# A change to a kernel

A Trainium2 kernel in raw Bass. Each change is traced through the code before it is run; then its result is given, and at the end why.

## The inputs

From the reference program:

~~~python
D_MODEL = 1024
BATCH = 1
SEQ = 256
DEPTH = 1
DEC_BATCH = 8
DEC_SEQ = 4
PAST_LEN = 2048
PAGE_SIZE = 128
N_META = 16
CHUNK = 64
EPS = 1e-6
H_A = 8
DK_A = 128
DV_A = 128
CONV_W = 4
CONV_CH = 2 * H_A * DK_A + H_A * DV_A
H_B = 4
DK_B = 128
DV_B = 256
GATE_RANK = 16
GATE_TAU = 16.0
N_GROUPS = 4
EXPERTS_PER_GROUP = 8
N_EXPERTS = N_GROUPS * EXPERTS_PER_GROUP
TOP_K_FINE = 2
D_FF_E = 256
COL_SIZES = (CONV_CH, H_A * DV_A, H_A, H_A, H_B * DK_B, H_B * DK_B, H_B * DV_B, H_B * DV_B, GATE_RANK, D_MODEL, D_MODEL)
IN_COLS = sum(COL_SIZES)
kernel_name = 'hybrid_gdn_gla_hmoe_step'
F32 = jnp.float32
_drawn_inputs = setup_inputs
def setup_inputs(seed: int = 0) -> dict:
    key = jax.random.key(seed)
    ks = jax.random.split(key, 32)
    def nrm(i, shape, scale):
        return jax.random.normal(ks[i], shape, F32) * scale
    dt = jnp.exp(jax.random.uniform(ks[10], (DEPTH, H_A), F32, minval=float(np.log(1e-3)), maxval=float(np.log(1e-1))))
    return {
        'x_prompt': nrm(0, (BATCH, SEQ, D_MODEL), 1.0),
        'x_sample': nrm(1, (DEC_BATCH, DEC_SEQ, D_MODEL), 1.0),
        'state_delta': nrm(2, (DEPTH, DEC_BATCH, H_A, DK_A, DV_A), 0.1),
        'state_conv': nrm(3, (DEPTH, DEC_BATCH, CONV_W - 1, CONV_CH), 1.0),
        'state_gla': nrm(4, (DEPTH, DEC_BATCH, H_B, DK_B, DV_B), 0.5),
        'meta_tokens': nrm(5, (N_META, D_MODEL), 1.0),
        'norm_mix': 1.0 + nrm(6, (DEPTH, D_MODEL), 0.02),
        'w_in': nrm(7, (DEPTH, D_MODEL, IN_COLS), D_MODEL ** -0.5),
        'conv_w': nrm(8, (DEPTH, CONV_W, CONV_CH), CONV_W ** -0.5),
        'a_log': jnp.log(jax.random.uniform(ks[9], (DEPTH, H_A), F32, minval=1.0, maxval=16.0)),
        'dt_bias': dt + jnp.log(-jnp.expm1(-dt)),
        'norm_a': 1.0 + nrm(11, (DEPTH, DV_A), 0.02),
        'gla_gate_up': nrm(12, (DEPTH, GATE_RANK, H_B * DK_B), GATE_RANK ** -0.5),
        'gla_gate_bias': nrm(13, (DEPTH, H_B * DK_B), 0.1),
        'norm_b': 1.0 + nrm(14, (DEPTH, DV_B), 0.02),
        'w_proj_a': nrm(15, (DEPTH, H_A * DV_A, D_MODEL), (H_A * DV_A) ** -0.5),
        'w_proj_b': nrm(16, (DEPTH, H_B * DV_B, D_MODEL), (H_B * DV_B) ** -0.5),
        'w_out': nrm(17, (DEPTH, D_MODEL, D_MODEL), D_MODEL ** -0.5),
        'norm_ffn': 1.0 + nrm(18, (DEPTH, D_MODEL), 0.02),
        'router_group_w': nrm(19, (DEPTH, D_MODEL, N_GROUPS), D_MODEL ** -0.5),
        'router_group_b': nrm(20, (DEPTH, N_GROUPS), 0.01),
        'router_expert_w': nrm(21, (DEPTH, D_MODEL, N_EXPERTS), D_MODEL ** -0.5),
        'router_expert_b': nrm(22, (DEPTH, N_EXPERTS), 0.01),
        'expert_w_gate': nrm(23, (DEPTH, N_EXPERTS, D_MODEL, D_FF_E), D_MODEL ** -0.5),
        'expert_w_up': nrm(24, (DEPTH, N_EXPERTS, D_MODEL, D_FF_E), D_MODEL ** -0.5),
        'expert_w_down': nrm(25, (DEPTH, N_EXPERTS, D_FF_E, D_MODEL), D_FF_E ** -0.5),
        'norm_final': 1.0 + nrm(26, (D_MODEL,), 0.02),
    }
def setup_inputs(seed=0):
    import zlib
    import numpy as np
    out = dict(_drawn_inputs(seed))
    spreads = {}
    factors = {'norm_a': 14.441,
     'norm_b': 10.637,
     'router_group_b': 8.0,
     'router_expert_b': 12.597,
     'norm_final': 7.806,
     'norm_ffn': 5.454}
    for name, (base, spread) in spreads.items():
        noise = np.random.default_rng([zlib.crc32(name.encode()), seed]).standard_normal(out[name].shape)
        drawn = base * np.exp(spread * noise) if base else spread * noise
        out[name] = jnp.asarray(drawn.astype(out[name].dtype))
    for name, factor in factors.items():
        out[name] = (out[name] * factor).astype(out[name].dtype)
    return out
~~~

## The kernel

This version passes the check below. Parts that the changes do not touch are left out, as marked.

~~~python
from contextlib import ExitStack
import numpy as np
import concourse.bass as bass
from concourse import mybir
F32 = mybir.dt.float32
F32R = mybir.dt.float32r
I32 = mybir.dt.int32
ALU = mybir.AluOpType
ACT = mybir.ActivationFunctionType
AX = mybir.AxisListType
D = 1024
KB = D // 128
META, SEQ = 16, 256
TP = META + SEQ
NB, TS = 8, 4
NT = TP + NB * TS
L = (128, 128, NT - 256)
T0 = (0, 128, 256)
TAIL = TP - 256
# ... lines 20 to 30 left out
ESLOTS = 18
# ... lines 32 to 56 left out
def bc_last(ap, n):
    k = len(ap.shape)
    return ap.unsqueeze(k).to_broadcast([*ap.shape, n])
# ... lines 60 to 68 left out
class Core:
    def __init__(self, nc, ctx, i_, o_):
        self.nc, self.ctx, self.i_, self.o_ = nc, ctx, i_, o_
# ... lines 72 to 82 left out
        self.ident, self.U, self.SL, self.SU, self.BLK = (m[:, k, :] for k in range(5))
# ... lines 84 to 90 left out
        self.ones = sb("ones", [128, 128])
# ... lines 92 to 94 left out
        self.at = 0
# ... lines 96 to 114 left out
        self.psum = [ctx.enter_context(nc.psum_tensor(f"ps{k}", [128, 512], F32)) for k in range(8)]
# ... lines 116 to 118 left out
        self.unit_done = ctx.enter_context(nc.semaphore("unit_done"))
# ... lines 120 to 139 left out
    def carve(self, off, n, *dims):
        assert off + n <= self.AR, (off, n)
        return self.shaped(self.arena[:, off:off + n], dims)
# ... lines 143 to 150 left out
    def carve_r(self, off, n, *dims):
        assert off + n <= self.AR, (off, n)
        return self.rounded("arena", off, n, *dims)
# ... lines 154 to 157 left out
    def load_w(self, sp, n):
        if n >= SLOTS:
            sp.wait_ge(self.unit_done, units(n - SLOTS + 1))
# ... lines 161 to 167 left out
    def exp_slot(self, m):
        kind, at = EXP_HOME[m % ESLOTS]
# ... lines 170 to 174 left out
    def load_half_down(self, sp, m, half):
        w = self.i_["expert_w_down"][0][m - 2 * NE]
        c = slice(512 * half, 512 * half + 512)
        sp.dma_start(self.shaped(self.exp_slot(m), (2, D))[:, :, c], w.rearrange("(p j) c -> p j c", p=128)[:, :, c]).then_inc(
# ... lines 179 to 186 left out
    def load_x(self, sp, X, signal):
        xp = self.i_["x_prompt"]
        sp.dma_start(X[0:META, 0, :], self.i_["meta_tokens"][:, :]).then_inc(signal, 16)
        sp.dma_start(X[META:128, 0, :], xp[0, 0:112, :]).then_inc(signal, 16)
        sp.dma_start(X[:, 1, :], xp[0, 112:240, :]).then_inc(signal, 16)
        sp.dma_start(X[0:TAIL, 2, :], xp[0, 240:256, :]).then_inc(signal, 16)
        sp.dma_start(X[TAIL:L[2], 2, :], self.i_["x_sample"].rearrange("b t d -> (b t) d")).then_inc(signal, 16)
    def high_part(self, act, n, HI, home=None):
        self.arrived(act, n)
        if n >= 3 and home is None:
            act.wait_ge(self.unit_done, units(n - 2))
        self.nc.scalar.activation(HI[n % 3] if home is None else home, self.ring[:, n % SLOTS, :], ACT.Copy).then_inc(self.w_hi, 1)
    def low_part(self, eng, on, n, HI, home=None):
# ... lines 200 to 202 left out
        on.tensor_tensor(self.LOW[:, n % SLOTS, :], self.ring[:, n % SLOTS, :], HI[n % 3] if home is None else home, ALU.subtract).then_inc(self.w_lo, 1)
    def arrived(self, pe, n):
        pe.wait_ge(self.ring_in[n % SLOTS], 16 * (n // SLOTS + 1))
    def block_of_slot(self, pe, n, q, b, HI, xh=None, xl=None):
# ... lines 207 to 214 left out
        ins.then_inc(self.unit_done, 1)
    def first_block(self, pe, HI, arriving):
# ... lines 217 to 225 left out
        ins.then_inc(self.unit_done, 1)
# ... lines 227 to 232 left out
def front(k):
    nc, i_, o_ = k.nc, k.i_, k.o_
    ident, U, SL, SU, BLK, PAIR, GR = k.ident, k.U, k.SL, k.SU, k.BLK, k.PAIR, k.GR
    U3, SL3, SU3, R03, ones, seg, masks = k.U3, k.SL3, k.SU3, k.R03, k.ones, k.seg, k.masks
    hH, hL, oaT, psum, unit_done, w_in, lrT = k.hH, k.hL, k.oaT, k.psum, k.unit_done, k.w_in, k.lrT
    epsc, ss, rstd, nm, nf, cw, na, nb, sm, t1, t2 = k.epsc, k.ss, k.rstd, k.nm, k.nf, k.cw, k.na, k.nb, k.sm, k.t1, k.t2
    beta, nbeg, gg, kw, egl, egl3, gm3, hrow, hbc, rbias = k.beta, k.nbeg, k.gg, k.kw, k.egl, k.egl3, k.gm3, k.hrow, k.hbc, k.rbias
    KT = k.carve(0, HA * NT, HA, NT)
    Kd = k.carve(2432, 3072, 3, 8, 128)
    V = k.carve(5504, 3072, 3, 8, 128)
    X = k.carve(A1, 3072, 3, D)
    XN = k.carve(A1 + 3072, 3072, 3, D)
# ... lines 245 to 248 left out
    smT = k.carve(23424, NT)
    HI = [k.carve_r(21376, SW), k.carve_r(A1 + 9216, SW), k.carve_r(11480, SW)]
    XC = k.carve(A1, 3 * XW, 3, XW)
# ... lines 252 to 259 stand in the diff
    RS, RSP = k.carve(14136, NT), k.carve_r(13528, NT)
    HIST = [k.psum[4][:, 24 * b:24 * b + 24] if b < 21 else k.psum[3][:, 304 + 24 * (b - 21):328 + 24 * (b - 21)] for b in range(NCB)]
    s = named(nc, "front", """x0_in x1_in x2_in nm_in ws_in par_in late_in sc_in ident_ready mask_ready row_ready spread_ready rstd_ready xn_ready xT_done hH_ready xT_evac
        wsh_ready ws_ready small_done smT_ready small_ready
        hist_done hist_ready conv_ready conv_silu last_ready last_done last_evac sq_ready sqh_ready sql_ready ssum_done rs_ready rsh_ready rsl_ready rb_done
# ... lines 265 to 270 left out
    def _(sp):
        xp = i_["x_prompt"]
        sp.dma_start(X[0:META, 0, :], i_["meta_tokens"][:, :]).then_inc(s["x0_in"], 16)
        sp.dma_start(X[META:128, 0, :], xp[0, 0:112, :]).then_inc(s["x0_in"], 16)
        sp.dma_start(X[:, 1, :], xp[0, 112:240, :]).then_inc(s["x1_in"], 16)
        sp.dma_start(X[0:TAIL, 2, :], xp[0, 240:256, :]).then_inc(s["x2_in"], 16)
        sp.dma_start(X[TAIL:L[2], 2, :], i_["x_sample"].rearrange("b t d -> (b t) d")).then_inc(s["x2_in"], 16)
        sp.dma_start(nm, i_["norm_mix"][0].rearrange("(p j) -> p j", j=KB)).then_inc(s["nm_in"], 16)
        k.load_w(sp, 0)
        sp.dma_start(SC[0:24, :], i_["state_conv"][0].rearrange("b r c -> (b r) c")).then_inc(s["sc_in"], 16)
# ... lines 281 to 283 left out
        sp.dma_start(CWR[0:CW * NCB, :], i_["conv_w"][0].rearrange("i (b c) -> (i b) c", c=128)).then_inc(s["par_in"], 16)
        sp.dma_start(hrow[0:1, 0:8], i_["a_log"]).then_inc(s["par_in"], 16)
        sp.dma_start(hrow[0:1, 8:16], i_["dt_bias"]).then_inc(s["par_in"], 16)
# ... lines 287 to 289 left out
        sp.dma_start(na, i_["norm_a"][0].rearrange("(p a) -> p a", a=1)).then_inc(s["late_in"], 16)
        for a in range(2):
            sp.dma_start(nb[:, a:a + 1], i_["norm_b"][0, 128 * a:128 * a + 128].rearrange("(p a) -> p a", a=1)).then_inc(s["late_in"], 16)
        sp.dma_start(nf, i_["norm_ffn"][0].rearrange("(p j) -> p j", j=KB)).then_inc(s["late_in"], 16)
        sp.dma_start(rbias[:, 0:4], i_["router_group_b"][0].partition_broadcast(128)).then_inc(s["late_in"], 16)
        sp.dma_start(rbias[:, 4:36], i_["router_expert_b"][0].partition_broadcast(128)).then_inc(s["late_in"], 16)
# ... lines 296 to 300 left out
    def _(pl):
# ... lines 302 to 335 left out
        for r, m in ((1, 8), (2, 64), (3, 32), (4, 16)):
            v = GR[:, r, :].rearrange("p (a h b) -> p a h b", h=2, b=m)
            for h, src in ((0, SL), (1, U)):
                half = src.rearrange("p (a h b) -> p a h b", h=2, b=m)
                if r == 1 and h == 0:
                    link(nc.gpsimd.tensor_scalar(v[:, :, h, :], half[:, :, h, :], -1.0, None, ALU.mult))
                else:
                    link(nc.gpsimd.tensor_copy(v[:, :, h, :], half[:, :, h, :]))
# ... lines 344 to 368 left out
        for b in range(NCB):
            pl.wait_ge(s["hist_ready"], b + 1)
            x = XC[:, b % 3, :]
            nc.gpsimd.tensor_copy(LAST[:, b, 0:3], x[:, TP:TP + 3])
            nc.gpsimd.tensor_copy(LAST[:, b, 3:27].rearrange("p (a r) -> p a r", r=3),
                            x[:, XS:].rearrange("p (a r) -> p a r", r=TS + 3)[:, :, TS:]).then_inc(s["last_ready"], 1)
# ... lines 375 to 388 stand in the diff
        link = Chain(act, s["act_c"])
        act.preload_act_table_set(LN_EXP)
        act.wait_ge(s["ident_ready"], 1)
        for c in range(3):
            l = L[c]
            act.wait_ge(s[f"x{c}_in"], (32, 16, 32)[c])
            link(nc.scalar.activation(XN[0:l, c, :], X[0:l, c, :], ACT.Square, accum_out=ss[0:l, c:c + 1]))
            link(nc.scalar.activation(ss[0:l, c:c + 1], ss[0:l, c:c + 1], ACT.Ln, scale=1.0 / D, bias=epsc[0:l, :]))
# ... lines 397 to 406 left out
        for r in range(3):
            nc.scalar.activation(XC[:, r, 0:3], ones[:, 0:3], ACT.Copy, scale=0.0)
# ... lines 409 to 443 left out
        def silu(b):
            act.wait_ge(s["conv_ready"], b + 1)
            src = CV[:, b % 2, :]
            if b < 16:
                dst = (oaT if b < 8 else KT)[:, b % 8, :]
            else:
                if b >= 18:
                    act.wait_ge(s["vT_done"], b - 17)
                dst = VT[:, b % 2, :]
            nc.scalar.activation(dst[:, 0:TP], src[:, 0:TP], ACT.Silu)
            nc.scalar.activation(dst[:, TP:].rearrange("p (a r) -> p a r", r=TS),
# ... lines 455 to 463 stand in the diff
            if b == 0:
                act.wait_ge(s["hist_done"], 1)
            act.wait_ge(unit_done, b + 1)
# ... lines 467 to 486 left out
            if b == 20:
                act.wait_ge(s["ssum_done"], 16)
# ... lines 489 to 504 left out
    def _(dve):
# ... lines 506 to 511 left out
        for j in range(KB):
            dve.wait_ge(s["hH_ready"], j + 1)
            nc.vector.scalar_tensor_tensor(hL[:, j, :], psum[TB[j % 4]][:, 0:NT], nm[:, j:j + 1], hH[:, j, :],
                                           ALU.mult, ALU.subtract).then_inc(s["xT_evac"], 1)
        k.low_part(dve, nc.vector, 0, HI)
        dve.wait_ge(s["wsh_ready"], 1)
        nc.vector.tensor_tensor(WSL, wsm, WSH, ALU.subtract).then_inc(s["ws_ready"], 1)
# ... lines 519 to 549 left out
        for b in range(NCB):
            if b == 22:
                dve.wait_ge(s["rsh_ready"], 1)
                nc.vector.tensor_tensor(RSP[32:48, :], RS[32:48, :], RSP[32:48, :], ALU.subtract).then_inc(s["rsl_ready"], 1)
# ... lines 554 to 585 left out
    def _(pe):
        mm = nc.tensor.matmul
# ... lines 588 to 590 left out
        for _ in range(WARM):
# ... lines 592 to 604 left out
        def parameters():
            pe.wait_ge(s["xT_evac"], KB)
            pe.wait_ge(s["par_in"], 48)
            tr(psum[6][:, 0:CW * NCB], CWR[0:CW * NCB, :], CW * NCB).then_inc(s["par_done"], 1)
            mm(psum[6][:, 96:112], ones[0:1, :], hrow[0:1, :], start=True, stop=True).then_inc(s["par_done"], 1)
# ... lines 610 to 620 left out
        def decays():
# ... lines 622 to 624 left out
            for c in range(3):
# ... lines 626 to 629 left out
                if c < 2:
                    ins = mm(p[:, 16:24], ones[:, :], gg[:, c, :], start=True, stop=True)
                else:
                    ins = mm(psum[7][:, 96:168], ones[0:l, :], gm3[0:l, :, :].rearrange("p a b -> p (a b)"), start=True, stop=True)
                ins.then_inc(s["gsum_done"], 1)
        def square_sum(i):
            if i == 0:
# ... lines 637 to 644 stand in the diff
                pe.wait_ge(s["vT_evac"], h - 1)
            for c in range(3):
                ins = tr(psum[6 + h % 2][0:L[c], 128 * c:128 * c + 128], VT[:, h % 2, T0[c]:T0[c] + L[c]], 128)
# ... lines 648 to 657 left out
        for b in range(NCB):
# ... lines 659 to 664 left out
            if b == 0:
                parameters()
            if b == 1:
# ... lines 668 to 675 stand in the diff
                turn_v(b - 19)
            if b >= 21:
                turn_last(b - 21)
        def turn_k(h):
            pe.wait_ge(s["qk_ready"], h + 1)
            if h >= 2:
                pe.wait_ge(s["kT_evac"], h - 1)
# ... lines 683 to 703 stand in the diff
            if i in (8, 10, 12):
                turn_last(i // 2 - 1)
            if i == 6:
# ... lines 707 to 712 stand in the diff
def delta(k):
    core = k
    nc, i_, o_ = k.nc, k.i_, k.o_
    ident, U, SL, SU, BLK, PAIR = k.ident, k.U, k.SL, k.SU, k.BLK, k.PAIR
    U3, SL3, SU3, ones, PLACE, ROWS = k.U3, k.SL3, k.SU3, k.ones, k.PLACE, k.ROWS
    psum, unit_done, oaT, bank4, beta, nbeg, gg, egl, egl3 = k.psum, k.unit_done, k.oaT, k.bank4, k.beta, k.nbeg, k.gg, k.egl, k.egl3
    KT = k.carve(0, HA * NT, HA, NT)
# ... lines 720 to 737 left out
    S = k.carve(A1 + 15360, 1024, 8, 128)
# ... lines 739 to 746 left out
    def _(sp):
        for h in range(8):
            if h == 0:
                sp.wait_ge(k.stored, STORED_FRONT)
            sp.dma_start(sample_state(h), i_["state_delta"][0, :, h].rearrange("b k v -> k b v")).then_inc(s["sa_in"], 16)
        for hh in range(2):
            sp.wait_ge(s["p9_done"], 5 + hh)
            for x in range(2):
                for g in range(4):
                    at = TAIL + TS * (4 * x + g)
                    sp.dma_start(KR[hh][x][32 * g:32 * g + TS, :, :], Kd[at:at + TS, 2, 4 * hh:4 * hh + 4, :]).then_inc(s[f"kr{hh}_in"], 16)
# ... lines 758 to 763 left out
    def _(pl):
        for c in range(3):
# ... lines 766 to 782 left out
            for hh in range(2):
# ... lines 784 to 791 left out
                nc.gpsimd.tensor_tensor(w[bY][0:l, :, 0:l], bc_mid(ident[0:l, 0:l], 4), w[bB0][0:l, :, 0:l],
                                  ALU.subtract).then_inc(s["y1_ready"], 1)
# ... lines 794 to 815 left out
    def _(act):
# ... lines 817 to 887 left out
    def _(dve):
# ... lines 889 to 981 left out
    def _(pe):
        mm = nc.tensor.matmul
# ... lines 984 to 1171 left out
def gla(k):
    nc, i_, o_ = k.nc, k.i_, k.o_
    ident, U, SL, SL3, U3, R03, GR = k.ident, k.U, k.SL, k.SL3, k.U3, k.R03, k.GR
    PLACE, hH, hL, psum, bank4, unit_done, lrT, oaT = k.PLACE, k.hH, k.hL, k.psum, k.bank4, k.unit_done, k.lrT, k.oaT
# ... lines 1176 to 1183 left out
    S = k.carve(13696, 1024, HB, 256)
# ... lines 1185 to 1187 left out
    SQ, RS = ([k.carve(18816 + 608 * n + NT * p, NT) for p in range(2)] for n in range(2))
# ... lines 1189 to 1205 left out
    def _(sp):
# ... lines 1207 to 1223 left out
        for x in range(2):
            for g in range(4):
                to, at = slice(32 * g, 32 * g + TS), TAIL + TS * (4 * x + g)
# ... lines 1227 to 1234 left out
    def _(pl):
# ... lines 1236 to 1240 left out
            nc.gpsimd.tensor_tensor(SQ[h % 2], oaT[:, h, :], oaT[:, h, :], ALU.mult).then_inc(s["sq_ready"], 1)
# ... lines 1242 to 1253 left out
    def _(act):
# ... lines 1255 to 1329 left out
    def _(dve):
# ... lines 1331 to 1407 left out
    def _(pe):
        mm = nc.tensor.matmul
# ... lines 1410 to 1556 left out
X_AT = 17696
EXT = 4384
EXP_HOME = ([("ring", r) for r in range(4)] + [("arena", EXT + 3 * SW), ("arena", EXT + 4 * SW)]
            + [("ring", 4), ("arena", X_AT + 3072), ("arena", X_AT + 3072 + SW), ("ring", 5), ("arena", EXT), ("ring", 6), ("arena", EXT + SW)]
            + [("ring", 7), ("arena", EXT + 2 * SW), ("last", 1), ("arena", EXT + 5 * SW), ("last", 0)])
class RouteTiles:
    def __init__(self, k):
        mk = k.plain("masks", 8 * 128, 1664)
        at = [0]
# ... lines 1566 to 1574 left out
        self.sums = [take(3) for _ in range(14)]
        self.by4 = [take(12, 3, 4) for _ in range(4)]
        self.by8 = [take(24, 3, 8) for _ in range(6)]
def merge(k):
    nc, i_, o_ = k.nc, k.i_, k.o_
    oaT, ones, psum, unit_done, epsc, nb = k.oaT, k.ones, k.psum, k.unit_done, k.epsc, k.nb
    obT = k.carve(0, 8 * NT, 8, NT)
    X, XN, WR = k.routing()
    ss, rstd, nf, hT, ident, rbias = k.ss, k.rstd, k.nf, k.hT, k.ident, k.rbias
    MG_AT = X_AT - 8 * NT
    LASTH = k.carve_r(EXT + 2 * SW, SW)
    SQX = k.oaT.rearrange("p j t -> p (j t)")[:, 0:D]
# ... lines 1587 to 1590 left out
    RS = k.carve(11008 + 2 * NT, 2 * NT, 2, NT)
    assert MG_AT >= EXT + 5 * SW
    HI = [k.carve_r(at, SW) for at in (4384, 4384 + SW, 21984)]
    OAH = [k.carve_r(at, NT) for at in (*(X_AT + 3072 + NT * j for j in range(4)), 24032, 24032 + NT, 24032 + 2 * NT, 2432)]
    OAL = k.rounded("oaT", 0, HA * NT, HA, NT)
    OBH, MGH = k.hH, k.hL
    OBL, MGL = k.carve_r(0, 8 * NT, 8, NT), k.carve_r(MG_AT, 8 * NT, 8, NT)
    SQ = [k.carve(X_AT + 3072 + 2 * NT * p, 2 * NT, 2, NT) for p in range(2)]
    T = k.tiles = RouteTiles(k)
    LT, nfj = T.LT, k.nm
    s = named(nc, "merge", """x_in par_in io_ready wr_ready lt_ready sq_ready sum_done rs_ready on_ready silu_ready gated gate_ready ya_ready yb_ready mg_ready
# ... lines 1602 to 1609 left out
    @block.sync
    def _(sp):
        sp.wait_ge(k.stored, STORED_GLA)
# ... lines 1613 to 1618 stand in the diff
        for m in range(4):
            sp.wait_ge(unit_done, units(N_PRE - SLOTS + m + 1))
            k.load_expert(sp, m)
# ... lines 1622 to 1624 left out
        for q, last in enumerate((9, 11, 13, 17)):
            sp.wait_ge(unit_done, units(N_WO) + 9 + q)
            for m in range((6, 9, 11, 13)[q], last):
# ... lines 1628 to 1634 stand in the diff
        for h in range(HB):
            if h >= 2:
                pl.wait_ge(s["sum_done"], h - 1)
            v = obT[:, h::4, :]
            nc.gpsimd.tensor_tensor(SQ[h % 2][:, :, :], v, v, ALU.mult).then_inc(s["sq_ready"], 1)
        for j in range(8):
            pl.wait_ge(s["oah_ready"], j + 1)
            nc.gpsimd.tensor_tensor(OAL[:, j, :], oaT[:, j, :], OAH[j], ALU.subtract).then_inc(s["oal_ready"], 1)
# ... lines 1643 to 1649 stand in the diff
        nc.gpsimd.memset(XN[:, 2, :], 0.0).then_inc(s["pad_ready"], 1)
        link(nc.gpsimd.iota(T.IOI, [[1, CAP]], base=0, channel_multiplier=0))
        for e in range(8):
# ... lines 1653 to 1659 left out
    def _(act):
# ... lines 1661 to 1672 left out
        for u in range(16):
            act.wait_ge(unit_done, base + u + 1)
# ... lines 1675 to 1683 left out
        for u in range(16, 32):
            act.wait_ge(unit_done, base + u + 1)
# ... lines 1686 to 1712 left out
    def _(dve):
# ... lines 1714 to 1730 left out
        for b in range(8):
            dve.wait_ge(unit_done, base + 32 + b + 1)
# ... lines 1733 to 1735 left out
            nc.vector.tensor_tensor(ob(OBL, b), ob(obT, b), OBH[:, b, :], ALU.subtract).then_inc(s["obl_ready"], 1)
        def merged_low(b):
            dve.wait_ge(s["mgh_ready"], b + 1)
            nc.vector.tensor_tensor(MGL[:, b, :], MG[:, b, :], MGH[:, b, :], ALU.subtract).then_inc(s["mgl_ready"], 1)
        for b in range(8):
            dve.wait_ge(unit_done, base + 40 + b + 1)
# ... lines 1742 to 1763 left out
        for u in range(12):
            c, q = divmod(u, 4)
            dve.wait_ge(unit_done, base + 48 + u + 1)
# ... lines 1767 to 1777 left out
    def _(pe):
        mm = nc.tensor.matmul
        def square_sum(h):
            pe.wait_ge(s["sq_ready"], h + 1)
            for e in range(2):
                ins = mm(psum[SB[h]][:, 0:NT], ones[:, :], SQ[h % 2][:, e, :], start=(e == 0), stop=(e == 1))
            ins.then_inc(s["sum_done"], 1)
# ... lines 1785 to 1826 left out
        for u in range(12):
# ... lines 1828 to 1842 left out
            ins.then_inc(unit_done, 1)
# ... lines 1844 to 1855 left out
def experts(k):
    nc, i_, o_ = k.nc, k.i_, k.o_
    ident, SU, ones, psum, epsc, nf = k.ident, k.SU, k.ones, k.psum, k.epsc, k.nf
    X, XN, _ = k.routing()
    WN = [psum[2], psum[3]]
    XG = [k.carve(at, 1024, KB, 128) for at in (16672, 3072)]
# ... lines 1862 to 1872 left out
    eq4, ky4, oh4, ex4 = T.by4
    le, eq8, ky8, oh1, oh2, wt8 = T.by8
    TE4 = TE.rearrange("p (c g e) -> p c g e", g=4, e=8)
# ... lines 1876 to 1882 stand in the diff
    QUADS, LOADS = NE // 4, 3 * NE
# ... lines 1884 to 1890 stand in the diff
            body(0)
        eng.wait_ge(s["cnt_ready"], 1)
        count = eng.value_load(k.cnti[0:1, 0:1], min_val=0, max_val=NT)
        if early:
            body(0)
        if between is not None:
            between()
        with eng.If(count > CAP):
            with eng.Fori(1, PASSES) as p:
                body(p)
            if closing is not None:
                closing()
    @block.sync
    def _(sp):
        def one_pass(v):
            first = isinstance(v, int)
            if not first:
                sp.wait_ge(s["y_added"], v * 6 * QUADS)
            def left_by(m):
                i, r = divmod(m - ESLOTS, 12)
                if r < 4:
                    sp.wait_ge(s["gt_done"], v * QUADS + i + 1)
                elif r < 8:
                    sp.wait_ge(s["gu_done"], v * QUADS + i + 1)
                else:
                    sp.wait_ge(s["dn_done"], v * 2 * QUADS + 2 * i + 2)
            for m in range(ESLOTS if first else 0, LOADS - 4):
                if m >= ESLOTS:
                    left_by(m)
                k.load_expert(sp, m)
# ... lines 1921 to 1929 stand in the diff
        def store(c, src):
            if c == 0:
                sp.dma_start(yp[0:112, :], src[META:128, :]).then_inc(s["out_done"], 16)
# ... lines 1933 to 1937 left out
        def stores():
            for c in range(3):
                sp.wait_ge(*((s["left_ready"], c + 1) if c < 2 else (s["left_last"], 1)))
                sp.wait_ge(s["right_ready"], c + 1)
# ... lines 1942 to 1949 stand in the diff
            sp.wait_ge(s["out_done"], 128)
        more_passes(sp, one_pass, stores, stores_again, early=True)
    @block.gpsimd
    def _(pl):
        for c in range(2):
            l = L[c]
            pl.wait_ge(s["r3_ready"], c + 1)
            pl.wait_ge(s["left_weighed"], c + 1)
            nc.gpsimd.tensor_scalar(FIN[c][0:l, 0:512], FIN[c][0:l, 0:512], rstd[0:l, c:c + 1], None, ALU.mult).then_inc(s["left_ready"], 1)
    @block.scalar
    def _(act):
        link = Chain(act, s["act_c"])
        def inverse_rms(signal, added):
            for c in range(3):
                l = L[c]
                act.wait_ge(added, c + 1)
                link(nc.scalar.activation(SQX[0:l, :], X[0:l, c, 0:512], ACT.Square, accum_out=ss[0:l, c:c + 1]))
                link(nc.scalar.activation(ss[0:l, c:c + 1], ss[0:l, c:c + 1], ACT.Identity, scale=1 / D, bias=epsc[0:l, :]))
                link(nc.scalar.activation(SQX[0:l, :], X[0:l, c, 512:1024], ACT.Square, accum_out=ss2[0:l, c:c + 1]))
                link(nc.scalar.activation(ss2[0:l, c:c + 1], ss2[0:l, c:c + 1], ACT.Ln, scale=1 / D, bias=ss[0:l, c:c + 1]))
# ... lines 1970 to 1974 left out
        def places_by_slot(v, i):
            act.wait_ge(s["ptx_done"], v * QUADS + i + 1)
            act.wait_ge(s["cmb_ready"], v * QUADS + i + 1)
            if i >= 2:
                act.wait_ge(s["sc_done"], v * 6 * QUADS + 6 * (i - 1))
            nc.scalar.activation(PT[i % 2], psum[3][:, 32:32 + NT], ACT.Copy).then_inc(s["pt_ready"], 1)
        def gate(v, i):
            act.wait_ge(s["gt_done"], v * QUADS + i + 1)
            if i >= 2:
                act.wait_ge(s["h_ready"], v * QUADS + i - 1)
            nc.scalar.activation(SIL[i % 2], psum[i % 2][:, 0:256], ACT.Silu).then_inc(s["sil_ready"], 1)
        def hidden(v, i):
            act.wait_ge(s["t_done"], v * QUADS + i + 1)
            if i >= 2:
                act.wait_ge(s["dn_done"], v * 2 * QUADS + 2 * (i - 1))
            nc.scalar.activation(HT[i % 2][:, :, :], psum[i % 2][:, 0:256].rearrange("p (j t) -> p j t", j=2),
                                 ACT.Copy).then_inc(s["ht_ready"], 1)
        def outputs(v, i):
            if i:
                act.wait_ge(s["sc_done"], v * 6 * QUADS + 6 * i)
            for half in range(2):
                if half and i == QUADS - 1 and isinstance(v, int):
                    left_squares()
                act.wait_ge(s["dn_done"], v * 2 * QUADS + 2 * i + half + 1)
                nc.scalar.activation(OG[:, 512 * half:512 * half + 512], psum[4 + half][:, :], ACT.Copy).then_inc(s["og_ready"], 1)
        def left_squares():
            for c in range(3):
                l = L[c]
                act.wait_ge(s["y_added"], LAST_ADD + c + 1)
                if c:
                    act.wait_ge(s["left_summed"], c)
                nc.scalar.activation(SQX[0:l, 0:512], X[0:l, c, 0:512], ACT.Square, accum_out=ss[0:l, c:c + 1]).then_inc(s["left_summed"], 1)
        def first_norm():
            act.wait_ge(s["bias_ready"], 2)
            for c in range(3):
                l = L[c]
                act.wait_ge(s["y_added"], LAST_ADD + 3 + c + 1)
# ... lines 2012 to 2015 left out
            act.wait_ge(s["left_weighed"], 3)
            nc.scalar.activation(FIN[2][0:L[2], 0:512], FIN[2][0:L[2], 0:512], ACT.Copy, scale=rstd[0:L[2], 2:3]).then_inc(s["left_last"], 1)
        def one_pass(v):
# ... lines 2019 to 2031 left out
    def _(dve):
# ... lines 2033 to 2042 left out
        V.tensor_tensor(ex4, lg, bc_last(gmax, 4), ALU.subtract).then_inc(s["d4_ready"], 1)
# ... lines 2044 to 2048 left out
        V.tensor_tensor(w2, a2, a1, ALU.subtract).then_inc(s["d2_ready"], 1)
# ... lines 2050 to 2084 left out
        def tokens(v, i, u):
            dve.wait_ge(s["xg_done"], v * 2 * QUADS + 2 * i + u + 1)
            if u == 0 and i >= 2:
                dve.wait_ge(s["gu_done"], v * QUADS + i - 1)
# ... lines 2089 to 2096 left out
        def activated(v, i):
# ... lines 2098 to 2102 left out
            V.scalar_tensor_tensor(H[i % 2].rearrange("t (j p) -> t p j", j=2), SIL[i % 2].rearrange("t (p j) -> t p j", j=2),
                                   CMB[:, i:i + 1], psum[i % 2][:, 256:512].rearrange("t (p j) -> t p j", j=2), ALU.mult, ALU.mult).then_inc(s["h_ready"], 1)
        def add(v, i, u):
            half, c = divmod(u, 3)
            n = 6 * i + u
            dve.wait_ge(s["sc_done"], v * 6 * QUADS + n + 1)
            if i:
                dve.wait_ge(s["y_added"], v * 6 * QUADS + n - 5)
            x = X[0:L[c], c, 512 * half:512 * half + 512]
            V.tensor_tensor(x, x, psum[6 + u % 2][0:L[c], :], ALU.add).then_inc(s["y_added"], 1)
        def weighed_left():
            for c in range(3):
                l = L[c]
                dve.wait_ge(s["y_added"], LAST_ADD + c + 1)
                if c == 0:
                    dve.wait_ge(s["wn_ready"], 1)
                V.tensor_tensor(FIN[c][0:l, 0:512], X[0:l, c, 0:512], WN[0][0:l, :], ALU.mult).then_inc(s["left_weighed"], 1)
            dve.wait_ge(s["left_summed"], 3)
            V.tensor_scalar(ss[:, 0:2], ss[:, 0:2], 1 / D, EPS, ALU.mult, ALU.add).then_inc(s["bias_ready"], 1)
            V.tensor_scalar(ss[0:L[2], 2:3], ss[0:L[2], 2:3], 1 / D, EPS, ALU.mult, ALU.add).then_inc(s["bias_ready"], 1)
        def scaled_right():
            for c in range(3):
                l = L[c]
                dve.wait_ge(s["y_added"], LAST_ADD + 3 + c + 1)
                dve.wait_ge(s["r3_ready"], c + 1)
                V.scalar_tensor_tensor(FIN[c][0:l, 512:1024], X[0:l, c, 512:1024], rstd[0:l, c:c + 1], WN[1][0:l, :], ALU.mult, ALU.mult).then_inc(s["right_ready"], 1)
        def one_pass(v):
            if not isinstance(v, int):
                dve.wait_ge(s["y_added"], v * 6 * QUADS)
                for c in range(3):
                    ins = V.tensor_scalar(key[:, c, :], key[:, c, :], -float(CAP), None, ALU.add)
                ins.then_inc(s["key_back"], 1)
                dve.wait_ge(s["key_back"], v)
# ... lines 2136 to 2157 left out
        def norm_again():
            for c in range(3):
                dve.drain().then_inc(s["x2_again"], 1)
            dve.wait_ge(s["r3_again"], 3)
            dve.wait_ge(s["wn_ready"], 2)
            for c in range(3):
                l = L[c]
                for half in range(2):
                    x = X[0:l, c, 512 * half:512 * half + 512]
                    V.scalar_tensor_tensor(x, x, rstd[0:l, c:c + 1], WN[half][0:l, :], ALU.mult, ALU.mult).then_inc(s["again_ready"], 1)
        more_passes(dve, one_pass, scaled_right, norm_again)
    @block.tensor
    def _(pe):
        mm, tr = nc.tensor.matmul, nc.tensor.transpose
        def idle_turns(n, o):
            for _ in range(n):
                mm(o, ident, ident, start=True, stop=True)
# ... lines 2175 to 2186 left out
        def gather(v, i, u):
            pe.wait_ge(s["p_ready"], v * QUADS + i + 1)
            if u == 0 and i:
                pe.wait_ge(s["pt_ready"], v * QUADS + i)
                pe.wait_ge(s["cmb_ready"], v * QUADS + i)
# ... lines 2192 to 2196 left out
        def turn_places(v, i):
# ... lines 2198 to 2200 left out
            for c in range(3):
                ins = mm(psum[3][:, 32 + 128 * c:32 + 128 * c + L[c]], P[i % 2][:, c, :], ident[:, 0:L[c]], start=True, stop=True)
            ins.then_inc(s["ptx_done"], 1)
        def arrived(v, m, half=0):
            for t in range(4):
                if half:
# ... lines 2207 to 2210 left out
        def gate_or_up(v, i, kind, lo=0, hi=KB):
# ... lines 2212 to 2217 left out
            if hi == KB:
                ins.then_inc(s["gu_done"] if kind else s["gt_done"], 1)
        def turn(v, i):
            pe.wait_ge(s["h_ready"], v * QUADS + i + 1)
            for j in range(2):
                ins = tr(psum[i % 2][:, 128 * j:128 * j + 128], H[i % 2][:, 128 * j:128 * j + 128], ident)
            ins.then_inc(s["t_done"], 1)
        def down(v, i, halves=(0, 1)):
            pe.wait_ge(s["ht_ready"], v * QUADS + i + 1)
            if i:
                pe.wait_ge(s["og_ready"], v * 2 * QUADS + 2 * i)
            for half in halves:
                arrived(v, 12 * i + 8, half if i == QUADS - 1 else 0)
                for j in range(2):
                    for t in range(4):
                        w = k.shaped(k.exp_slot(12 * i + 8 + t), (2, 1024))
                        ins = mm(psum[4 + half][32 * t:32 * t + 32, :], HT[i % 2][:, j, 32 * t:32 * t + 32],
                                 w[:, j, 512 * half:512 * half + 512], start=(j == 0), stop=(j == 1))
                ins.then_inc(s["dn_done"], 1)
        def scatter(v, i, u):
            half, c = divmod(u, 3)
            if c == 0:
                pe.wait_ge(s["og_ready"], v * 2 * QUADS + 2 * i + half + 1)
            if u == 0:
                pe.wait_ge(s["pt_ready"], v * QUADS + i + 1)
            n = 6 * i + u
# ... lines 2244 to 2253 stand in the diff
            gather(v, 0, 1)
            pe.wait_ge(s["xg_ready"], v * 2 * QUADS + 1)
            gate_or_up(v, 0, 0, 0, KB // 2)
# ... lines 2257 to 2259 left out
            for i in range(QUADS):
                free = psum[(i + 1) % 2][:, 0:128]
                pe.wait_ge(s["xg_ready"], v * 2 * QUADS + 2 * i + 2)
                if i >= 2:
                    pe.wait_ge(s["ht_ready"], v * QUADS + i - 1)
                gate_or_up(v, i, 0, 0 if i else KB // 2)
                if i:
                    for u in range(6):
# ... lines 2268 to 2273 stand in the diff
                if i + 1 < QUADS:
                    gather(v, i + 1, 0)
                if i + 1 < QUADS:
                    down(v, i)
                    gather(v, i + 1, 1)
# ... lines 2279 to 2295 stand in the diff
        k = Core(nc, ctx, i_, o_)
        front(k)
        delta(k)
# ... lines 2299 to 2301 left out
_INS = ['x_prompt', 'x_sample', 'state_delta', 'state_conv', 'state_gla', 'meta_tokens', 'norm_mix', 'w_in',
        'conv_w', 'a_log', 'dt_bias', 'norm_a', 'gla_gate_up', 'gla_gate_bias', 'norm_b', 'w_proj_a', 'w_proj_b',
        'w_out', 'norm_ffn', 'router_group_w', 'router_group_b', 'router_expert_w', 'router_expert_b',
        'expert_w_gate', 'expert_w_up', 'expert_w_down', 'norm_final']
_OUTS = {'y_p': (1, SEQ, D), 'y_s': (NB, TS, D), 'sd_p': (1, 1, HA, 128, 128), 'conv_p': (1, 1, CW - 1, CONV),
# ... lines 2307 to 2314 left out
    arrays, ins, outs = {}, {}, {}
# ... lines 2316 to 2318 left out
        ins[name] = nc.dram_tensor(f"in_{name}", a.shape, _mybir.dt.from_np(a.dtype), kind="ExternalInput").ap()
# ... lines 2320 to 2324 left out
~~~

## The check

Each version is built for the chip and then run in the instruction-level simulator with its race detector on. The run must end, and the outputs must be finite and agree with the reference within bounds. A version can fail by a data race, a semaphore race, a deadlock, NaN or inf, wrong values, a read of memory that it has not written, or a refusal by the build. The simulator fills memory that was never written with NaN and refuses most reads of bytes that still belong to an earlier tile.

## Change 1, to the kernel above

~~~diff
--- before.py
+++ after.py
@@ -252,8 +252,8 @@
     CV = k.carve(A1 + 3 * XW, 2 * XW, 2, XW)
     VT = k.carve(A1 + 5 * XW, 2 * NT, 2, NT)
     LAST = k.carve(A1 + 5 * XW + 2 * NT, NCB * 27, NCB, 27)
-    SQ = k.carve(13528, 2 * NT, 2, NT)
-    SQL, SQH = k.carve_r(13528, 2 * NT, 2, NT), k.carve_r(19840, 2 * NT, 2, NT)
+    SQ, SQL = ([carve(at, NT) for at in (13528, 13528 + NT, 23424)] for carve in (k.carve, k.carve_r))
+    SQH = k.carve_r(19840, 3 * NT, 3, NT)
     WSH, WSL = k.carve_r(23728, KB * 48, KB, 48), k.carve_r(24112, KB * 48, KB, 48)
     STRIP, ROW = k.carve(24496, 64), k.carve_r(24496, 64)
     SPREAD = k.carve_r(21376, 2048, 16, 128)
@@ -375,14 +375,16 @@
             if 3 <= b < 19:
                 i = b - 3
                 pl.wait_ge(s["sq_ready"], i + 1)
-                if i >= 2:
-                    pl.wait_ge(s["ssum_done"], i - 1)
-                nc.gpsimd.tensor_copy(SQH[:, i % 2, :], SQ[:, i % 2, :]).then_inc(s["sqh_ready"], 1)
+                if i >= 3:
+                    pl.wait_ge(s["ssum_done"], i - 2)
+                nc.gpsimd.tensor_copy(SQH[:, i % 3, :], SQ[i % 3]).then_inc(s["sqh_ready"], 1)
                 pl.wait_ge(s["sqh_ready"], i + 1)
-                nc.gpsimd.tensor_tensor(SQL[:, i % 2, :], SQ[:, i % 2, :], SQH[:, i % 2, :], ALU.subtract).then_inc(s["sql_ready"], 1)
-            if b == 19:
-                pl.wait_ge(unit_done, 20)
-                nc.gpsimd.tensor_tensor(SPREAD[0:48, :, :], bc_last(ident[0:48, 0:16], 128), bc_last(ident[0:48, 32:48], 128),
+                nc.gpsimd.tensor_tensor(SQL[i % 3], SQ[i % 3], SQH[:, i % 3, :], ALU.subtract).then_inc(s["sql_ready"], 1)
+            if 19 <= b < 23:
+                if b == 19:
+                    pl.wait_ge(unit_done, 20)
+                at = 4 * (b - 19)
+                nc.gpsimd.tensor_tensor(SPREAD[0:48, at:at + 4, :], bc_last(ident[0:48, at:at + 4], 128), bc_last(ident[0:48, 32 + at:36 + at], 128),
                                         ALU.add).then_inc(s["spread_ready"], 1)
     @block.scalar
     def _(act):
@@ -455,9 +457,9 @@
                          src[:, XS:XS + 56].rearrange("p (a r) -> p a r", r=TS + 3)[:, :, 0:TS], ACT.Silu).then_inc(s["conv_silu"], 1)
             if b < 16:
                 act.wait_ge(s["conv_silu"], b + 1)
-                if b >= 2:
-                    act.wait_ge(s["ssum_done"], b - 1)
-                nc.scalar.activation(SQ[:, b % 2, :], dst, ACT.Square).then_inc(s["sq_ready"], 1)
+                if b >= 3:
+                    act.wait_ge(s["ssum_done"], b - 2)
+                nc.scalar.activation(SQ[b % 3], dst, ACT.Square).then_inc(s["sq_ready"], 1)
         for b in range(NCB):
             if b == 7:
                 decays()
@@ -637,8 +639,8 @@
                 pe.wait_ge(s["row_ready"], 1)
             pe.wait_ge(s["sql_ready"], i + 1)
             row = ROW[:, 15 - i:63 - i]
-            mm(psum[3][0:48, 0:NT], row, SQH[:, i % 2, :], start=(i == 0), stop=False)
-            mm(psum[3][0:48, 0:NT], row, SQL[:, i % 2, :], start=False, stop=(i == 15)).then_inc(s["ssum_done"], 1)
+            mm(psum[3][0:48, 0:NT], row, SQH[:, i % 3, :], start=(i == 0), stop=False)
+            mm(psum[3][0:48, 0:NT], row, SQL[i % 3], start=False, stop=(i == 15)).then_inc(s["ssum_done"], 1)
         def turn_v(h):
             pe.wait_ge(s["conv_silu"], 17 + h)
             if h >= 2:
@@ -668,8 +670,8 @@
                 small()
             if b == 6:
                 decays()
-            if 4 <= b < 20:
-                square_sum(b - 4)
+            if 5 <= b < 21:
+                square_sum(b - 5)
             if b >= 19:
                 if b == 19:
                     pe.wait_ge(s["gsum_ready"], 3)
@@ -683,21 +685,27 @@
             for c in range(3):
                 ins = tr(psum[6 + h % 2][0:L[c], 128 * c:128 * c + 128], KT[:, h, T0[c]:T0[c] + L[c]], 128)
             ins.then_inc(s["kT_done"], 1)
+        def idle_turns(n):
+            for _ in range(n):
+                mm(psum[3][:, 0:128], ident, ident, start=True, stop=True)
         def spread(i):
             if i < 3:
                 pe.wait_ge(s["hist_ready"], 22 + i)
             else:
                 pe.wait_ge(s["qk_ready"], i - 2)
             mm(psum[i % 3][:, 0:NT], SPREAD[0:48, KEYS_FIRST[i][1], :], RSP[0:48, :], start=True, stop=True).then_inc(s["rb_done"], 1)
-        pe.wait_ge(s["spread_ready"], 1)
+        pe.wait_ge(s["spread_ready"], 4)
         pe.wait_ge(s["rsl_ready"], 1)
         for i in range(3):
             spread(i)
+        idle_turns(6)
         turn_v(5)
         spread(3)
         spread(4)
+        idle_turns(4)
         turn_v(6)
         spread(5)
+        idle_turns(4)
         turn_v(7)
         for i in range(6, 16):
             spread(i)
@@ -707,6 +715,7 @@
                 pe.wait_ge(s["vT_evac"], 8)
             if 6 <= i < 14:
                 turn_k(i - 6)
+                idle_turns(1)
     ctx.close()
     nc.clear_and_free_semaphores(list(s.values()))
     nc.all_engine_barrier()
@@ -1613,6 +1622,7 @@
         k.load_x(sp, X, s["x_in"])
         sp.dma_start(WR[:, :, 0:4], i_["router_group_w"][0].rearrange("(j p) g -> p j g", p=128)).then_inc(s["par_in"], 16)
         sp.dma_start(WR[:, :, 4:36], i_["router_expert_w"][0].rearrange("(j p) e -> p j e", p=128)).then_inc(s["par_in"], 16)
+        sp.dma_start(X[64:65, 2, :], i_["norm_final"].partition_broadcast(1)).then_inc(s["par_in"], 16)
         sp.dma_start(nfj, i_["norm_ffn"][0].rearrange("(j p) -> p j", p=128), allow_slow_non_contiguous=True).then_inc(s["par_in"], 16)
         for n in range(N_Z + 6, N_PRE):
             k.load_w(sp, n)
@@ -1628,7 +1638,7 @@
                 k.load_expert(sp, m)
         sp.wait_ge(s["rt_done"], 3)
         k.load_expert(sp, 17)
-        sp.wait_ge(s["par_in"], 48)
+        sp.wait_ge(s["par_in"], 64)
     @block.gpsimd
     def _(pl):
         link = Chain(pl, s["pool_c"])
@@ -1643,7 +1653,7 @@
         for n in range(N_PA, N_PRE - 1):
             k.low_part(pl, nc.gpsimd, n, HI)
         k.low_part(pl, nc.gpsimd, N_PRE - 1, HI, LASTH)
-        pl.wait_ge(s["par_in"], 48)
+        pl.wait_ge(s["par_in"], 64)
         nc.gpsimd.tensor_tensor(WR, WR, bc_last(nfj, 36), ALU.mult).then_inc(s["wr_ready"], 1)
         nc.gpsimd.memset(LT[:, :, :], 0.0).then_inc(s["lt_ready"], 1)
         pl.wait_ge(unit_done, base + 48)
@@ -1876,7 +1886,7 @@
     WARM, IDLE = (16, 4), (6, 8)
     s = named(nc, "experts", """d4_ready ex4_ready d2_ready w2_ready oh_ready
         rank_done comb_ready cnt_ready p_ready xg_done xg_ready ptx_done cmb_ready pt_ready
-        gt_done gu_done sil_ready h_ready t_done ht_ready dn_done og_ready sc_done y_added key_back left_summed left_weighed wn_in wn_ready bias_ready left_ready left_last right_ready
+        gt_done gu_done sil_ready h_ready t_done ht_ready dn_done og_ready sc_done y_added key_back left_summed left_weighed wn_ready bias_ready left_ready left_last right_ready
         r3_ready x2_again r3_again again_ready out_done act_c dve_c""")
     ctx = ExitStack()
     block = ctx.enter_context(nc.Block())
@@ -1884,7 +1894,7 @@
     LAST_ADD = 6 * (QUADS - 1)
     spent = [k.exp_slot(m) for m in (LOADS - 12, LOADS - 11)]
     FIN = [spent[0][:, 0:D], spent[0][:, D:2 * D], spent[1][:, 0:D]]
-    WNR = spent[1][0:1, D:2 * D]
+    WNR = X[64:65, 2, :]
     PASSES = -(-NT // CAP)
     def more_passes(eng, body, between=None, closing=None, early=False):
         if not early:
@@ -1921,9 +1931,6 @@
             for m in range(LOADS - 4, LOADS):
                 left_by(m)
                 k.load_half_down(sp, m, 0)
-            if first:
-                sp.wait_ge(s["gt_done"], QUADS)
-                sp.dma_start(WNR, i_["norm_final"].partition_broadcast(1)).then_inc(s["wn_in"], 16)
             for m in range(LOADS - 4, LOADS):
                 k.load_half_down(sp, m, 1)
         yp, ys = o_["y_p"][0], o_["y_s"].rearrange("b t d -> (b t) d")
@@ -1942,8 +1949,6 @@
                 store(c, FIN[c])
             sp.wait_ge(s["out_done"], 64)
         def stores_again():
-            sp.wait_ge(s["x2_again"], 3)
-            sp.dma_start(WNR, i_["norm_final"].partition_broadcast(1)).then_inc(s["wn_in"], 16)
             sp.wait_ge(s["again_ready"], 6)
             for c in range(3):
                 store(c, X[:, c, :])
@@ -2244,10 +2249,9 @@
             if n >= 2:
                 pe.wait_ge(s["y_added"], v * 6 * QUADS + n - 1)
             mm(psum[6 + u % 2][0:L[c], :], PT[i % 2][:, T0[c]:T0[c] + L[c]], OG[:, 512 * half:512 * half + 512], start=True, stop=True).then_inc(s["sc_done"], 1)
-        def spread_norm(n):
-            pe.wait_ge(s["wn_in"], 16 * n)
+        def spread_norm():
             for half in range(2):
-                ins = mm(WN[half][:, :], ones[0:1, :], WNR[:, 512 * half:512 * half + 512], start=True, stop=True)
+                ins = mm(WN[half][:, :], ones[64:65, :], WNR[:, 512 * half:512 * half + 512], start=True, stop=True)
             ins.then_inc(s["wn_ready"], 1)
         def one_pass(v):
             gather(v, 0, 0)
@@ -2268,6 +2272,10 @@
                         scatter(v, i - 1, u)
                 else:
                     idle_turns(IDLE[0], free)
+                if i == QUADS - 1 and isinstance(v, int):
+                    pe.wait_ge(s["pt_ready"], QUADS)
+                    pe.wait_ge(s["cmb_ready"], QUADS)
+                    spread_norm()
                 pe.wait_ge(s["sil_ready"], v * QUADS + i + 1)
                 gate_or_up(v, i, 1)
                 turn(v, i)
@@ -2279,17 +2287,11 @@
                     turn_places(v, i + 1)
                     idle_turns(IDLE[1], free)
             for half in range(2):
-                if half:
-                    if isinstance(v, int):
-                        pe.wait_ge(s["pt_ready"], QUADS)
-                        pe.wait_ge(s["cmb_ready"], QUADS)
-                        spread_norm(1)
-                    idle_turns(IDLE[0], psum[0][:, 0:128])
                 down(v, QUADS - 1, (half,))
                 for u in range(3 * half, 3 * half + 3):
                     scatter(v, QUADS - 1, u)
             pe.wait_ge(s["y_added"], v * 6 * QUADS + 6 * QUADS)
-        more_passes(pe, one_pass, None, lambda: spread_norm(2))
+        more_passes(pe, one_pass, None, spread_norm)
     ctx.close()
 def build(nc, i_, o_):
     with ExitStack() as ctx:
~~~

### Trace

1. Hunks in order.
- Front carves: `SQ, SQL` become three-entry lists at 13528, 13832 and 23424. `SQH` at 19840 grows to 3*304 words.
- Pool: modulus 3, waits `ssum_done` i-2. SPREAD is built in four quarters at b=19..22, giving four `spread_ready` increments.
- Scalar: `SQ[b % 3]`, waits `ssum_done` b-2.
- PE: slots mod 3, and `square_sum(b - 5)` for b=5..20.
- PE tail: `idle_turns` into `psum[3][:, 0:128]`, `spread_ready` 4.
- Merge: norm_final is loaded into `X[64:65, 2, :]`. `par_in` waits become 64.
- Experts: `wn_in` is gone, WNR is X row 64, and `spread_norm` moves into iteration QUADS-1. The SP loads of WNR are gone.

2. Do the new front carves collide? NT=304. The first two SQ slots cover 13528..14136, as before; RS starts at 14136. The third covers 23424..23728, exactly `smT = k.carve(23424, NT)`, and WSH starts at 23728. SQH covers 19840..20752, below HI[0] at 21376. The 304 words from 20448 are new; lines 245 to 248, left out, may place short-lived staging there. The first write is at Pool b=5, i=2, after `sq_ready` 3. `CWR` is read by PE in `parameters()` at b=0, before that by the chain through `unit_done`. Nothing printed is a collision there.

3. Is smT dead before SQ[2] is written? The first writer is scalar's silu(2), after `conv_ready` 3, behind DVE's block 2, behind `hist_ready` 3, behind `unit_done` 3. PE calls `small()` at b=1, before block 2's products, and the TensorE page says matmuls complete in program order. A read of smT in `small()` is therefore over. Lines 610 to 620 are left out. `decays()` at PE b=6 multiplies `gg`, which must already be derived from the small columns, so their transposes should precede it. This rests partly on unseen lines.

4. Three-slot counts. Scalar b=3 waits `ssum_done` 1, which square_sum(0) gives, the last reader of slot 0. Middle b=8: slot 2 was used by i=5, and `ssum_done` 6 covers it. Last b=15 waits 13, covering i=12, slot 0. Pool i=3 waits 1, and i=15 waits 13: the same. SQL is written in place over SQ by Pool; scalar's rewrite is behind PE's read, which is behind `sql_ready`. Pool's second instruction waits `sqh_ready` i+1. The counts close.

5. Does the later `square_sum` hang? The range 5..20 gives i=0..15, 16 increments, as `ssum_done` 16 needs. Scalar at b=20 waits for 16, which PE gives only in iteration 20. Before that, scalar passes `act.wait_ge(unit_done, b + 1)`, that is 21, so block 20 is done and PE has only square_sum(15) ahead. That needs `sql_ready` 16, from Pool b=18, which needs `hist_ready` 19 and silu(15). PE iteration 19 also ran turn_v(0), needing `conv_silu` 17, so silu(16) must precede scalar's wait at 20. The scalar lag is in lines left out; with CV two deep it is at most a couple of blocks. No cycle is visible. Scalar silu(b) needing square_sum(b-3) at PE b+2 is the same PE iteration that the old code needed.

6. HIST[21..23] share bank 3 at columns 304 on. Square sums now end at PE 20. Scalar's wait for 16 at its b=20 precedes the reads of HIST[21]; earlier HIST reads are in bank 4. No new bank conflict.

7. SPREAD quarters: at=0,4,8,12; `ident` columns at..at+4 and 32+at..36+at, last 44..48. Shapes are [48,4,128] on each side. Rows 0..47 and all 16 groups are covered. HI[0] is free by `unit_done` 20, since its blocks ended at 15. PE waits for 4 after its block loop; Pool's b=22 needs `hist_ready` 23, which scalar gives without PE's tail. PE had one wait and it was raised.

8. `idle_turns` in bank 3: who may still read it? The first call follows spread(2), which waits `hist_ready` 24, so HIST reads are over. The sum's readers feed RS, then RSP, then `rsl_ready`, which PE has waited for. turn_v uses psum[6+h%2], as does turn_k; spread uses banks 0..2. The bank of `turn_last` is left out (648 to 657); at b=21 bank 3 still held live HIST columns, so bank 3 would be an odd home for it. Operands are `ident` twice, [128,128], legal.

9. Row 64 of X chunk 2. L[2]=48, so tokens occupy rows 0..47, and `load_x` writes only those. Printed ScalarE and VectorE accesses of X use `0:l` or `0:L[c]`. The zero padding goes to `XN[:, 2, :]`, another tile. X is 17696..20768; XG ends at 16672+1024=17696, the slot at EXT+5*SW ends at 16672, and SQ and the expert slots begin at 20768. Row 64 thus survives, rewritten by nobody printed. The DMA shape is [1,1024], as before.

10. `par_in`: four DMAs make 64. Both printed waits were raised. SP waits 64 before merge's block ends, so the bytes have landed before experts begin. A wait of 48 elsewhere would lie in lines left out; none is printed.

11. Is `mm(..., ones[64:65, :], WNR...)` legal? Both operands start at partition 64; the TensorE page allows row tiles at 0/32/64/96. `ones` is read whole as [128,128] elsewhere, so row 64 is written.

12. `spread_norm` moved: banks 2 and 3 at i=QUADS-1. PE has waited `xg_ready` 2*(QUADS-1)+2, so both gathered halves have been evacuated. `pt_ready` QUADS and `cmb_ready` QUADS cover bank 3's other readers. Afterwards `gather` and `turn_places` are guarded by `i + 1 < QUADS`, and gate, up and turn use banks 0 and 1. WN stays until DVE reads it.

13. Can these waits hang? turn_places(QUADS-1) was issued in iteration QUADS-2. Scalar's places_by_slot(QUADS-1) wants `sc_done` 6*(QUADS-2), already given. It hangs only if scalar puts places(i) after hidden(i), or DVE puts the CMB copy after its wait for `gu_done` i. Lines 2019 to 2031 and 2098 to 2102 are left out; `activated` reads CMB[:, i], so the copy comes before it. turn_places runs an iteration ahead, which fits an early copy. No cycle is shown.

14. Closing call: `spread_norm` without a wait. PE's pass ended on `y_added`, and its scatters waited `pt_ready`, behind `cmb_ready`; so banks 2 and 3 have no reader left. DVE's scaled_right precedes its pass-1 `p_ready`, which PE's gather waits for. norm_again waits `wn_ready` 2. The dropped `x2_again` wait on SP guarded only the DMA, and the scalar side still has its own wait.

15. Weighing: every printed count, bank and operand agrees. The riskiest new access is SQ[2] over smT, closed by PE order through `unit_done` 3 if the transposes sit in `small()`. Next is the earlier wait for `pt_ready` and `cmb_ready`. The forecast is a pass, with a race on smT or a hang in the last quad as residual risks.

Verdict before the run: it passes the check (chance of passing: 77 in 100).

### Result

The version passed the check. It also gave the right result on a Trainium2 chip.

## Why change 1 passed

A near version failed with a data race:

~~~text
PsumBankConflict: PSUM bank conflict (core 0): Activation READ(ps5) and the earlier PE WRITE(ps5) both use PSUM bank 5, partitions 0-31, and nothing orders them: the earlier instruction is PE instruction #784 and engine Activation is only synchronized with PE instructions through #783.
Prior Instruction I-2189 :  PE Matmult out=[dt.float32@ps5_set:[[512, 128], [1, 128]]] in=[dt.float32@masks_set:[[2688, 128], [1, 128]], dt.float32@masks_set:[[2688, 128], [1, 128]]] start_tensor_calc=True stop_tensor_calc=True tile_size=(128, 128) tile_position=(0, 0) 
[cut]
~~~

From that version to this one:

~~~diff
--- before.py
+++ after.py
@@ -688,5 +688,5 @@
         def idle_turns(n):
             for _ in range(n):
-                mm(psum[5][:, 0:128], ident, ident, start=True, stop=True)
+                mm(psum[3][:, 0:128], ident, ident, start=True, stop=True)
         def spread(i):
             if i < 3:
~~~

The fragile addition is filler work: `idle_turns` writes 128 columns of a PSUM bank with nothing waiting on it, so its bank must have no reader left on another engine. This version uses `psum[3][:, 0:128]`. Bank 3 held the square sums and `HIST[21]` to `HIST[23]`. Before the first call PE has passed `pe.wait_ge(s["rsl_ready"], 1)`, which comes after the sums became RS and RSP, and `spread(2)`, which waits `hist_ready` 24. The spreads write `psum[i % 3]`, and the printed turns use `psum[6 + h % 2]`.

The near version differs only in that line: it wrote `psum[5]`. The message names a `dt.float32@ps5_set` matmul with both inputs from `masks_set`, which fits `ident, ident`, as PE #784. Activation then reads ps5 while synchronized with PE only through #783. The instruction reading ps5 is not printed; it is likely the evacuation of `turn_last`.

The rule comes from the message and the PSUM page: two engines on one bank and the same partitions need an order, whatever columns they touch. The page says the chip does not arbitrate and raises an error. No chip run of the bank 5 version is shown; this version's right result there is given.

The trace in hindsight. Step 8 decided it: it asked who still reads bank 3 and closed that with `rsl_ready` and `hist_ready` 24. Step 15 ranked smT above this bank, though the near version broke on the filler's bank.

Step 7 is likely false: "since its blocks ended at 15". The places in merge (`HI` at 21984, then `OAH` at 24032) fit SW at 2048, which is two 128-column blocks a slot, so HI[0] last held slot 9, blocks 18 and 19, matching `unit_done` 20.

The other recounted numbers hold. Steps 2, 3, 5 and 13 leaned on left-out lines. The pass settles, for this run, the doubts on smT and on a hang in the last quad. Step 8 left `turn_last`'s bank open; the near run makes bank 5 likely.

To carry over. When filler matmuls are added to a PE stream, list every other engine's accesses to the chosen PSUM bank and name what orders each one with the filler, such as a wait that PE has already passed after it; disjoint columns do not help.
